# A change to a kernel

A Trainium2 kernel in raw Bass. Each change is traced through the code before it is run; then its result is given, and at the end why.

## The inputs

From the reference program:

~~~python
D_MODEL = 1024
BATCH = 1
SEQ = 1024
DEPTH = 1
HEAD_DIM = 64
Q_BLOCK = 128
NSA_HEADS = 8
NSA_KV = 1
NSA_GROUP = NSA_HEADS // NSA_KV
CMP_STRIDE = 16
CMP_LEN = 2 * CMP_STRIDE
CMP_HID = 256
SEL_BLOCK = 64
SEL_TOPK = 8
NSA_WINDOW = 512
SB_HEADS = 4
SWA_HEADS = 4
SWA_KV = 2
SWA_GROUP = SWA_HEADS // SWA_KV
SWA_WINDOW = 128
N_EXPERTS = 16
N_GROUPS = 4
EXPERTS_PER_GROUP = N_EXPERTS // N_GROUPS
TOP_K = 2
D_EXPERT = D_MODEL // 2
MOE_BLOCK = 512
N_BRANCH = 3
EPS = 1e-6
NEG = -1e30
BIG = 1e30
A_WIDTH = NSA_HEADS * HEAD_DIM
B_WIDTH = SB_HEADS * HEAD_DIM
C_WIDTH = SWA_HEADS * HEAD_DIM
IN_WIDTHS = (A_WIDTH, 6 * NSA_KV * HEAD_DIM, 3 * NSA_HEADS, 3 * B_WIDTH, C_WIDTH, 2 * SWA_KV * HEAD_DIM, N_BRANCH * D_MODEL)
N_IN = sum(IN_WIDTHS)
kernel_name = "hybrid_nsa_stickbreak_swa_moe"
f32 = jnp.float32
_drawn_inputs = setup_inputs
def setup_inputs(seed: int = 0) -> dict:
    key = jax.random.key(seed)
    ks = jax.random.split(key, 27)
    nrm = lambda k, shape, s: jax.random.normal(k, shape, f32) * s
    L, D, HD = DEPTH, D_MODEL, HEAD_DIM
    return {
        "x": nrm(ks[0], (BATCH, SEQ, D), 1.0),
        "c": nrm(ks[1], (BATCH, D), 1.0),
        "w_ada": nrm(ks[2], (L, D, 6 * D), 0.5 * D ** -0.5),
        "b_ada": nrm(ks[3], (L, 6 * D), 0.02),
        "g_norm_mix": 1.0 + nrm(ks[4], (L, D), 0.02),
        "g_norm_moe": 1.0 + nrm(ks[5], (L, D), 0.02),
        "w_in": nrm(ks[6], (L, D, N_IN), D ** -0.5),
        "cmp_pe_k": nrm(ks[7], (L, CMP_LEN, HD), 0.02),
        "cmp_w1_k": nrm(ks[8], (L, CMP_LEN * HD, CMP_HID), (CMP_LEN * HD) ** -0.5),
        "cmp_w2_k": nrm(ks[9], (L, CMP_HID, HD), CMP_HID ** -0.5),
        "cmp_pe_v": nrm(ks[10], (L, CMP_LEN, HD), 0.02),
        "cmp_w1_v": nrm(ks[11], (L, CMP_LEN * HD, CMP_HID), (CMP_LEN * HD) ** -0.5),
        "cmp_w2_v": nrm(ks[12], (L, CMP_HID, HD), CMP_HID ** -0.5),
        "nsa_q_gain": 1.0 + nrm(ks[13], (L, HD), 0.02),
        "nsa_k_gain": 1.0 + nrm(ks[14], (L, 3, HD), 0.02),
        "swa_q_gain": 1.0 + nrm(ks[15], (L, HD), 0.02),
        "swa_k_gain": 1.0 + nrm(ks[16], (L, HD), 0.02),
        "swa_sinks": nrm(ks[17], (L, SWA_HEADS), 1.0),
        "w_branch_a": nrm(ks[18], (L, A_WIDTH, D), A_WIDTH ** -0.5),
        "w_branch_b": nrm(ks[19], (L, B_WIDTH, D), B_WIDTH ** -0.5),
        "w_branch_c": nrm(ks[20], (L, C_WIDTH, D), C_WIDTH ** -0.5),
        "w_out": nrm(ks[21], (L, D, D), D ** -0.5),
        "w_router": nrm(ks[22], (D, N_EXPERTS), D ** -0.5),
        "router_bias": nrm(ks[23], (N_EXPERTS,), 0.01),
        "w_exp_gate": nrm(ks[24], (L, N_EXPERTS, D, D_EXPERT), D ** -0.5),
        "w_exp_up": nrm(ks[25], (L, N_EXPERTS, D, D_EXPERT), D ** -0.5),
        "w_exp_down": nrm(ks[26], (L, N_EXPERTS, D_EXPERT, D), D_EXPERT ** -0.5),
    }
def setup_inputs(seed=0):
    import zlib
    import numpy as np
    out = dict(_drawn_inputs(seed))
    spreads = {}
    factors = {'g_norm_mix': 6.001,
     'g_norm_moe': 2.734,
     'cmp_pe_k': 8.0,
     'cmp_w2_k': 2.855,
     'cmp_pe_v': 8.0,
     'nsa_q_gain': 8.0,
     'nsa_k_gain': 8.0,
     'swa_q_gain': 6.429,
     'swa_k_gain': 6.577,
     'swa_sinks': 187.451}
    for name, (base, spread) in spreads.items():
        noise = np.random.default_rng([zlib.crc32(name.encode()), seed]).standard_normal(out[name].shape)
        drawn = base * np.exp(spread * noise) if base else spread * noise
        out[name] = __import__('jax').numpy.asarray(drawn.astype(out[name].dtype))
    for name, factor in factors.items():
        out[name] = (out[name] * factor).astype(out[name].dtype)
    return out
~~~

## The kernel

This version passes the check below. Parts that the changes do not touch are left out, as marked.

~~~python
from contextlib import ExitStack
import numpy as np
import concourse.bass as bass
from concourse import mybir
ALU = mybir.AluOpType
ACT = mybir.ActivationFunctionType
AX = mybir.AxisListType
F32 = mybir.dt.float32
F32R = mybir.dt.float32r
BF16 = mybir.dt.bfloat16
I32 = mybir.dt.int32
U32 = mybir.dt.uint32
P = 128
BANK = 512
HD = 64
EPS = 1e-6
MASKED = -1e30
NSA_H, SB_H, SWA_H = 8, 4, 4
CMP_STRIDE, CMP_LEN, CMP_HID = 16, 32, 256
SEL_BLOCK, SEL_TOPK, NSA_WINDOW = 64, 8, 512
N_GROUPS = 4
ROW_POS, ROW_SEL, AUG = 64, 96, 112
# ... lines 23 to 25 left out
NAMES = ("x", "c", "w_ada", "b_ada", "g_norm_mix", "g_norm_moe", "w_in", "cmp_pe_k", "cmp_w1_k", "cmp_w2_k", "cmp_pe_v",
# ... lines 27 to 32 left out
        self.eng, self.sem, self.n = eng, sem, 0
# ... lines 34 to 38 left out
def hybrid_trunk(nc, x, c, w_ada, b_ada, g_norm_mix, g_norm_moe, w_in, cmp_pe_k, cmp_w1_k, cmp_w2_k, cmp_pe_v,
                 cmp_w1_v, cmp_w2_v, nsa_q_gain, nsa_k_gain, swa_q_gain, swa_k_gain, swa_sinks, w_branch_a,
                 w_branch_b, w_branch_c, w_out, w_router, router_bias, w_exp_gate, w_exp_up, w_exp_down, out):
    _, T, D = x.shape
    NT, NK = T // P, D // P
# ... lines 44 to 46 left out
    NSEL = T // SEL_BLOCK
# ... lines 48 to 54 left out
    x2d = x.rearrange("b t d -> (b t) d")
# ... lines 56 to 59 left out
    with ctx:
# ... lines 61 to 66 left out
        def sem(name):
            return ctx.enter_context(nc.semaphore(name))
# ... lines 69 to 95 left out
        row_sets = [sb(f"rows{i}", [P, P]) for i in range(2)]
        rows, pe_rows = row_sets[0][0:9 * NK, :], row_sets[1][0:CMP_LEN, :]
        cols = sb("cols", [P, 9 * NK])
        mod = sb("mod", [P, 4 * NK])
        cond = sb("cond", [P, NK])
# ... lines 101 to 107 left out
        psum = ctx.enter_context(nc.psum_tensor("psum", [P, 8, BANK], F32))
        gain_q8, gain_sq8 = sb("gain_q8", [P, 1]), sb("gain_sq8", [P, 1])
        G_Q, G_KC, G_KS, G_KW, G_SQ, G_SK = (gain[:, i:i + 1] for i in range(6))
        SQ, SSX = 0, 16
        mod_a, mod_b = mod[:, 0:NK], mod[:, NK:2 * NK]
        mod_a2, mod_b2 = mod[:, 2 * NK:3 * NK], mod[:, 3 * NK:4 * NK]
        xt = [bc[:, i * D:(i + 1) * D] for i in range(NT)]
        x_junk = tmp[:, 2 * D:3 * D]
        tok = [tmp[:, i * 768:(i + 1) * 768] for i in range(2)]
        sq = tmp[:, 1536:2048]
        gm_bias = tmp[:, 3 * D:4 * D]
        kvcT = tmp[:, 2048:3072]
        blk = part_of(3, 0, 2048).rearrange("p (l j) -> p l j", l=CMP_LEN)
        tmp_gh, tmp_ge = tmp[0:NC, 2048:2560], tmp[0:NC, 2560:3072]
        tmp_gk = tmp[:, 1024:1152].rearrange("p (c m) -> p c m", c=2)
        tmp_gv = tmp[:, 1152:1408].rearrange("p (c m) -> p c m", c=2)
        small_in, gain_in, x_in = sem("small_in"), sem("gain_in"), [sem(f"x_in{i}") for i in range(NT)]
        w_in_slot = [sem(f"w_in_slot{i}") for i in range(5)]
        ada_ok, ada_read = sem("ada_ok"), sem("ada_read")
        tables = sem("tables")
        act_own, dve_own, pool_own = sem("act_own"), sem("dve_own"), sem("pool_own")
        rowsT, cond_e, cond_ok = sem("rowsT"), sem("cond_e"), sem("cond_ok")
        mod_ok = sem("mod_ok")
        x_sq, x_rstd, x_norm, xT_full, hT_dve, hT_act = (sem(s) for s in (
            "x_sq", "x_rstd", "x_norm", "xT_full", "hT_dve", "hT_act"))
        acc_full, acc_act, acc_dve = sem("acc_full"), sem("acc_act"), sem("acc_dve")
        squared, reduced, rstd_ok, tok_ok, tokT_full, tokT_dve, tokT_act = (sem(s) for s in (
            "squared", "reduced", "rstd_ok", "tok_ok", "tokT_full", "tokT_dve", "tokT_act"))
        cmp_dve, cmp_act, cmp_pe, kcmp_rstd = (sem(s) for s in ("cmp_dve", "cmp_act", "cmp_pe", "kcmp_rstd"))
        BLK, GELU_IN, GELU_OK, HID_OK, KCMP_TOK, KCMP_OK = range(1, 7)
        GELU_E, KCMP_SQ = range(1, 3)
# ... lines 139 to 145 stand in the diff
            return gm_bc[:, r % 2 * BANK:(r % 2 + 1) * BANK]
        def ada_slot(i):
            a = (kv if i == 3 else bc)[:, 0:SLOT].rearrange("p (k n) -> p k n", k=NK) if i >= 3 else slot(i)
            return a
        def heads_bank(r, i):
            return psum[:, (2 * (r % 2) if r >= NT else 0) + i, :]
        TOKCH = [(C_Q, A_W), (C_KV, 6 * HD + 3 * NSA_H), (C_VB, B_W + C_W), (C_KC, C_W)]
        loads = []
        for s in (1, 0):
            for h in range(2):
                loads.append([(ada_slot, wada[:, :, s * D + h * BANK:s * D + (h + 1) * BANK])])
        for c0, w in TOKCH:
            loads.append([(lambda i, w=w: slot(i, w=w), win[:, :, c0:c0 + w])])
        loads.append([(slot, win[:, :, C_QB:C_QB + 2 * B_W])])
        for h in range(2):
            l0 = h * CMP_LEN // 2
            loads.append([(lambda i, a=a: slot(i, k=16)[a * HD:(a + 1) * HD, :, :],
                           w.rearrange("o (l d) n -> d (o l) n", d=HD)[:, l0:l0 + 16, :])
                          for a, w in enumerate((cmp_w1_k, cmp_w1_v))])
        for s in (4, 3, 2, 5):
            for h in range(2):
                loads.append([(ada_slot, wada[:, :, s * D + h * BANK:s * D + (h + 1) * BANK])])
        L_SC, L_TOK, L_QKB, L_W1, L_ADA2, L_OUT = 0, 4, 8, 9, 11, 19
        HOME = [0, 1, 2, 3, 0, 1, 0, 1, 2, 0, 1, 2, 4, 2, 4, 2, 4, 2, 4]
        ORDER = [0, 1, 2, 3, 4, 5, 11, 12, 13, 14, 6, 15, 16, 17, 7, 18, 8, 9, 10]
        def slot_of(i):
            return HOME[i]
        slot_n = [[] for _ in range(5)]
        w_count = [0] * L_OUT
        for i in ORDER:
            s = slot_of(i)
            w_count[i] = 16 * len(loads[i]) + (w_count[slot_n[s][-1]] if slot_n[s] else 0)
# ... lines 178 to 183 left out
        def prev_of(i):
            s = slot_n[slot_of(i)]
            return s[s.index(i) - 1] if s.index(i) else None
        def wait_load(eng, i):
            eng.wait_ge(w_in_slot[slot_of(i)], w_count[i])
        def wait_used(eng, i):
            if i < L_TOK:
                eng.wait_ge(turned, i + 1)
            elif i <= L_QKB:
                eng.wait_ge(acc_full, NT * (i - L_TOK + 1))
            elif i < L_ADA2:
# ... lines 195 to 211 left out
        for n in range(NT):
# ... lines 213 to 218 left out
            for i, (kind, h, lo) in enumerate(order):
                slots.append(dict(n=n, i=i, unit=dict(kind=kind, h=h, n=n, lo=lo), ride=None, extra=[]))
            for h, i in enumerate((6, 9, 12, 15)):
# ... lines 222 to 227 left out
        before = None
        for q, s in enumerate(slots):
# ... lines 230 to 292 left out
        def wait_scores_read(eng, i):
# ... lines 294 to 296 left out
            elif u["kind"] == "sb":
                eng.wait_ge(sb_z, u["n"] * SB_H + u["h"] + 1)
            elif u["kind"] == "swa":
# ... lines 300 to 306 left out
        def evacuate_groups(eng, u, parity):
            for j, g in enumerate(u["groups"]):
# ... lines 309 to 313 left out
                if u["kind"] == "sel":
                    src = bank[ROW_SEL:AUG, 0:P].unsqueeze(1).to_broadcast([NSEL, NSA_H, P])
                    dst = qaT[ROW_SEL:AUG, u["n"], :, :]
                elif u["kind"] == "out":
                    src, dst = bank, heads[:, (u["n"] * 2 + j) * BANK:(u["n"] * 2 + j + 1) * BANK]
                else:
                    if u["v"] >= 2:
                        eng.wait_ge(pv_done, u["v"] - 1)
                    src, dst = bank[:, 0:w], probT[u["v"] % 2][:, 4 * j * P:4 * j * P + w]
                if parity == 0:
                    ins = nc.scalar.activation(dst, src, ACT.Copy)
                else:
                    ins = nc.vector.tensor_copy(dst, src)
# ... lines 327 to 383 left out
        wout_in = w_in_slot[0:2]
# ... lines 385 to 412 left out
        w_part, w_left = sb("w_part", [P, 2 * NT, 3], BF16), sb("w_left", [P, 2 * NT])
        iota_p, iota_b = swa_bias[:, 0, 0:P], swa_bias[:, 1, 0:N_BLK]
        slot_part = swa_bias[:, 2, 0:N_BLK]
        hot_p = bc[:, 6 * D:7 * D].bitcast(BF16).rearrange("p (a s) -> p a s", a=2 * NT)
        hot_b = bc[:, 4 * D:4 * D + 256].bitcast(BF16).rearrange("p (a b) -> p a b", a=2 * NT)
        hot_t = bc[:, 4 * D + 256:4 * D + 768].bitcast(BF16).rearrange("p (a c b) -> p a c b", a=2 * NT, c=2)
        hot_w = bc[:, 7 * D:7 * D + 768].bitcast(BF16).rearrange("p (a c b) -> p a c b", a=2 * NT, c=3)
        score_ok, plan_dve, plan_pe, routing_tables = (sem(s) for s in ("score_ok", "plan_dve", "plan_pe", "routing_tables"))
        CHOSEN, DEST, HOT, HOT_2, SLOT_IDX, HOT_W, SLOT_W = range(1, 8)
        RANK, SLOT_FULL, SLOT_W_FULL = range(1, 4)
        xs = kv[:, 2 * D:3 * D]
        xs_hi, xs_lo = (kv_r[:, i * D:(i + 1) * D].rearrange("p (k t) -> p k t", k=NK) for i in (3, 4))
        aT_hi, aT_lo = (kv_r[:, 5 * D + i * BANK:5 * D + (i + 1) * BANK].rearrange("p (k t) -> p k t", k=4) for i in range(2))
        silu_g, act_a = bc[:, 4 * D:4 * D + BANK], bc[:, 4 * D + BANK:5 * D]
        y_sb = bc[:, 5 * D:6 * D]
        ew_hi = [heads_r[:, 0:SLOT], heads_r[:, SLOT:2 * SLOT], bc_r[:, 0:SLOT]]
        def ew_lo(e, i):
            return part_of(3 * (e % 2) + i, r=1)
        def w_raw(e, i):
            return part_of(3 * (e % 2) + i)
        def as_k(w, i):
            return w.rearrange("p (k n) -> p k n", k=(NK, NK, 4)[i])
        expert_w = [sem(f"expert_w{i}") for i in range(6)]
        xs_in, xsT_half, xsT_full, xs_hi_ok, xs_lo_ok = (sem(s) for s in (
            "xs_in", "xsT_half", "xsT_full", "xs_hi_ok", "xs_lo_ok"))
        w_hi_ok, w_lo_ok = sem("w_hi_ok"), sem("w_lo_ok")
        gate_full, up_full, silu_ok, a_ok, aT_full, aT_hi_ok, aT_lo_ok, y_full, y_scaled, y_gated, y_out = (
            sem(s) for s in ("gate_full", "up_full", "silu_ok", "a_ok", "aT_full", "aT_hi_ok", "aT_lo_ok", "y_full", "y_scaled",
                             "y_gated", "y_out"))
        in_idx_ok, w_cur_ok, w_lo_pool, y_free = sem("in_idx_ok"), sem("w_cur_ok"), sem("w_lo_pool"), sem("y_free")
# ... lines 443 to 448 stand in the diff
            def load(i):
                p = prev_of(i)
                if p is not None:
# ... lines 452 to 469 stand in the diff
                if i == L_ADA2 + 1:
                    sp.wait_ge(xT_full, 4)
                load(i)
            sp.wait_ge(ada_read, 5)
            sp.dma_start(gab_dram, gab[:, 0:2 * D]).then_inc(gab_out, 16)
            def load_gate(g):
                hf, m, b = gate_of(g)
                sp.dma_start(gate_w[g % 2], win[:, :, C_MERGE + b * D + m * P:C_MERGE + b * D + (m + 1) * P]
                             ).then_inc(gate_in[g % 2], 16)
            sp.wait_ge(cmp_pe, HID_FULL)
            for g in range(2):
                load_gate(g)
            sp.dma_start(wr[:, :, :], w_router.rearrange("(k p) e -> p k e", p=P)).then_inc(wr_in, 16)
            sp.dma_start(rbias[:, :], router_bias.partition_broadcast(P)).then_inc(wr_in, 16)
            for g in range(N_GATE):
                hf, m, b = gate_of(g)
                sp.wait_ge(z_ok, g + 1)
                sp.dma_start(z_dram[m, :, (2 * b + hf) * BANK:(2 * b + hf + 1) * BANK], z_stage[g % 2]).then_inc(z_out[g % 2], 16)
                if g + 2 < N_GATE:
                    load_gate(g + 2)
                if g == 0:
                    sp.dma_start(xn_dram[T:T + P, :], x2d[0:P, :]).then_inc(spare_out, 16)
                    sp.dma_start(out2d[T:T + P, :], x2d[0:P, :]).then_inc(spare_out, 16)
            def load_branch(m):
                for w, k0, k1 in ((w_branch_a, 0, 4), (w_branch_b, 4, 6), (w_branch_c, 6, 8)):
                    sp.dma_start(branch_w(m)[:, k0:k1, :], w.rearrange("l (k p) n -> p (l k) n", p=P)[:, :, m * P:(m + 1) * P]
                                 ).then_inc(branch_in[m % 2], 16)
            def load_wout(h):
                sp.dma_start(wout_raw[h].rearrange("p (k n) -> p k n", k=NK),
                             w_out.rearrange("l (k p) n -> p (l k) n", p=P)[:, :, h * BANK:(h + 1) * BANK]).then_inc(wout_in[h], 16)
# ... lines 500 to 521 left out
            def load_rows(n):
                sp.dma_start(xr[n % 3], x2d[n * P:(n + 1) * P, :]).then_inc(xr_in[n % 3], 16)
# ... lines 524 to 532 left out
                sp.dma_start(xn_dram[(n - 1) * P:n * P, :], xn2).then_inc(xn2_out, 16)
                sp.dma_start(out2d[(n - 1) * P:n * P, :], x1[(n - 1) % 2]).then_inc(x1_out[(n - 1) % 2], 16)
            sp.wait_ge(out_full, 2 * NT)
            load_expert(0, 1)
            for i in range(3):
                load_expert(1, i)
            sp.wait_ge(plan_dve, DEST)
            for e in range(2, NE):
                b_next = sp.value_load(plan_i[0:1, NE + e - 1:NE + e], min_val=1, max_val=N_BLK - 1)
                for i, read in enumerate((gate_full, up_full, y_full)):
                    sp.wait_ge(read, b_next + 1)
                    sp.nop().then_inc(sp_go, 1)
                    load_expert(e, i)
        @block.gpsimd
        def _(pool):
            one = Chain(pool, pool_own)
            one(pool.memset(ident[:, :], 0.0))
            one(pool.affine_select(out=ident[:, :], in_=ident[:, :], compare_op=ALU.not_equal, fill=1.0, base=0,
                                   pattern=[[-1, P]], channel_multiplier=1))
            one(pool.tensor_copy(identb[:, :], ident[:, :]))
            one(pool.memset(gain[ROW_POS:ROW_SEL, 0:1], 8.0))
            one(pool.memset(ones_f[:, :], 1.0))
            pool.memset(half[:, :], -0.5).then_inc(tables, 1)
            for i, g in enumerate((nsa_q_gain, nsa_k_gain[:, 0, :], nsa_k_gain[:, 1, :], nsa_k_gain[:, 2, :],
                                   swa_q_gain, swa_k_gain)):
                for lo in ((0,) if i < 4 else (0, HD)):
                    pool.dma_start(gain[lo:lo + HD, i:i + 1], g.rearrange("o d -> d o")).then_inc(gain_in, 16)
            for a, g in enumerate((cmp_w2_k, cmp_w2_v)):
                pool.dma_start(w2[:, a, :, :], g.rearrange("o (c p) d -> p (o c) d", p=P)).then_inc(gain_in, 16)
            def row_scale(n):
                pool.wait_ge(x_sq, n + 1)
# ... lines 564 to 574 stand in the diff
            for s in range(4 * NT):
                if s + 2 < NT:
                    if s:
                        pool.wait_ge(rstd_ok, s)
                    row_scale(s + 2)
                    pool.wait_ge(x_rstd, s + 3)
                ng = (NSA_H, 2, SWA_H, 2)[s // NT]
                m, r = stp[:, 8:8 + ng], stp[:, 16:16 + ng]
                pool.wait_ge(reduced, s + 1)
                if s:
                    pool.wait_ge(tok_ok, s)
                one(pool.tensor_scalar(m, st[:, SQ:SQ + ng], 1.0 / HD, EPS, ALU.mult, ALU.add))
                pool.tensor_tensor(r, m, half[:, 0:ng], ALU.pow).then_inc(rstd_ok, 1)
            pool.wait_ge(rstd_ok, 4 * NT)
            for t, base, step, mult in ((tri_causal, 0, -1, 1), (tri_low, -1, 1, -1), (tri_strict, -1, -1, 1)):
                one(pool.memset(t[:, :], 0.0))
                one(pool.affine_select(out=t[:, :], in_=t[:, :], compare_op=ALU.is_ge, fill=MASKED, base=base,
                                       pattern=[[step, P]], channel_multiplier=mult))
            one(pool.memset(stair[:, :], 0.0))
            one(pool.affine_select(out=stair[:, :], in_=stair[:, :], compare_op=ALU.is_ge, fill=MASKED,
                                   base=16 * 56 - (CMP_LEN - 1), pattern=[[-CMP_STRIDE, 120]], channel_multiplier=1))
            one(pool.iota(swa_bias[:, 0, :], pattern=[[-1, 2 * P]], base=P, channel_multiplier=1,
                          allow_small_or_imprecise_dtypes=True))
            for h in reversed(range(SWA_H)):
                one(pool.tensor_scalar(swa_bias[:, h, :], swa_bias[:, 0, :], -alibi_slope(h), 0.0, ALU.mult, ALU.add))
            for h in range(SWA_H):
                one(pool.affine_select(out=swa_bias[:, h, :], in_=swa_bias[:, h, :], compare_op=ALU.is_ge,
                                       fill=MASKED, base=P, pattern=[[-1, 2 * P]], channel_multiplier=1))
                one(pool.affine_select(out=swa_bias[:, h, :], in_=swa_bias[:, h, :], compare_op=ALU.is_ge,
                                       fill=MASKED, base=-1, pattern=[[1, 2 * P]], channel_multiplier=-1))
            for k in (kwinT, kslcT):
# ... lines 606 to 622 left out
            pool.iota(stp[:, 30:31], pattern=[[0, 1]], base=0, channel_multiplier=1,
                      allow_small_or_imprecise_dtypes=True).then_inc(tables, 1)
            pool.wait_ge(tables, 3)
# ... lines 626 to 630 left out
            for m, r in enumerate(rides):
# ... lines 632 to 670 left out
                pool.wait_ge(y_gated, j + 1)
                pool.nop().then_inc(pool_go, 1)
                pool.indirect_dma_start(out2d, bass.IndirectOffsetOnAxis(ap=out_idx[:, 0:1], axis=0), y_sb, None,
                                        compute_op=ALU.add).then_inc(y_out, 16)
            def expert_weights_rest(e):
                pool.wait_ge(w_hi_ok, 6 * e + 6)
                pool.tensor_tensor(ew_lo(e, 2)[:, SLOT // 2:SLOT], w_raw(e, 2)[:, SLOT // 2:SLOT], ew_hi[2][:, SLOT // 2:SLOT].bitcast(F32),
                                   ALU.subtract).then_inc(w_lo_pool, 1)
            pool.wait_ge(plan_dve, SLOT_IDX)
            gather(slice(2, 3), 1)
            pool.nop().then_inc(y_free, 1)
            n_blk = pool.value_load(plan_i[0:1, 2 * NE:2 * NE + 1], min_val=NE, max_val=N_BLK - 1)
            pool.wait_ge(xs_in, 16)
            pool.wait_ge(xsT_full, 2)
            gather(slice(3, 4), 2)
            b_next = 0
            for e in range(NE):
                b_e, b_next = b_next, pool.value_load(plan_i[0:1, NE + e + 1:NE + e + 2], min_val=1, max_val=N_BLK - 1)
                expert_weights_rest(e)
                with pool.Fori(b_e, b_next) as j:
                    add_rows(j)
                    pool.wait_ge(xs_in, j * 16 + 32)
                    pool.wait_ge(xsT_full, j + 3)
                    gather(bass.ds(j + 4, 1), j + 3)
                    pool.wait_ge(y_out, j * 16 + 16)
                    pool.nop().then_inc(y_free, 1)
            add_rows(n_blk)
            pool.wait_ge(xs_in, n_blk * 16 + 32)
            pool.wait_ge(y_out, n_blk * 16 + 16)
            pool.nop().then_inc(pool_go, 1)
# ... lines 701 to 706 stand in the diff
            def row_square(n):
                act.wait_ge(x_in[n], 16)
                if n:
                    act.wait_ge(x_sq, n)
                act.activation(x_junk, xt[n], ACT.Square, accum_out=st[:, SSX + n:SSX + n + 1]).then_inc(x_sq, 1)
            def tokens_out_act(m):
                act.wait_ge(xT_full, m + 1)
                act.wait_ge(mod_ok, 1)
                for k in range(4, 8):
                    ins = act.activation(hT[:, k, m * P:(m + 1) * P], psum[:, 1 if m == 1 else 3, (k - 4) * P:(k - 3) * P], ACT.Identity,
                                         bias=mod_b[:, k:k + 1], scale=mod_a[:, k:k + 1])
                ins.then_inc(hT_act, 1)
            row_square(0)
            row_square(1)
            tokens_out_act(0)
            act.wait_ge(gain_in, 16 * 10)
            act.wait_ge(tables, 2)
            for s in range(4 * NT + 1):
                ch, n = divmod(s, NT)
                a = psum[:, 4 + s % 3, :]
                if s + 2 < NT:
                    row_square(s + 2)
                if s + 1 < NT:
                    tokens_out_act(s + 1)
                if s < 4 * NT:
                    act.wait_ge(acc_full, s + 1)
                    if s:
                        act.wait_ge(reduced, s)
                    if ch == 0:
                        act.activation(sq[:, 0:A_W], a[:, 0:A_W], ACT.Square).then_inc(squared, 1)
                    elif ch == 1:
# ... lines 738 to 743 left out
                    elif ch == 2:
# ... lines 745 to 749 left out
                if s:
# ... lines 751 to 758 left out
                    elif pch == 1:
                        act.activation(kslcT[0:HD, ts], b1[0:HD, 0:P], ACT.Copy, scale=G_KS[0:HD, :])
                        ins = act.activation(kwinT[0:HD, ts], b1[0:HD, P:2 * P], ACT.Copy, scale=G_KW[0:HD, :])
                    elif pch == 2:
# ... lines 763 to 807 left out
            for q, s in enumerate(slots):
                u = s["unit"]
                if u:
# ... lines 811 to 814 left out
                    src = score_buf(u)[:, 0:w]
                    col = {"win": 0, "slc": NSA_H, "swa": 2 * NSA_H}[k] + u["h"]
                    if k == "swa":
                        src = swa_s[u["h"] % 2][:, 0:w]
                        act.activation(sink_e[:, u["h"]:u["h"] + 1], sink[:, u["h"]:u["h"] + 1], ACT.Exp,
                                       bias=negm[:, q % 4:q % 4 + 1])
                    act.activation(prob[q % 2][:, 0:w], src, ACT.Exp, bias=negm[:, q % 4:q % 4 + 1],
# ... lines 822 to 859 left out
                elif 0 <= q - SPLIT0 - (NT - 1) < 2:
# ... lines 861 to 901 left out
            def expert_weights_hi(e, b_e):
                for i, read in enumerate((gate_full, up_full, y_full)):
# ... lines 904 to 924 left out
                b_e, b_next = b_next, act.value_load(plan_i[0:1, NE + e + 1:NE + e + 2], min_val=1, max_val=N_BLK - 1)
                if e:
                    expert_weights_hi(e, b_e)
                with act.Fori(b_e, b_next) as j:
                    act.wait_ge(gate_full, j + 2)
                    act.activation(silu_g, psum[:, 0, :], ACT.Silu).then_inc(silu_ok, 1)
                    act.wait_ge(aT_full, j * 2 + 1)
                    act.activation(aT_hi[:, 0:2, :], psum[:, 4, 0:2 * P].rearrange("p (k t) -> p k t", k=2),
                                   ACT.Copy).then_inc(aT_hi_ok, 1)
                    act.wait_ge(aT_full, j * 2 + 2)
                    act.activation(aT_hi[:, 2:4, :], psum[:, 7, 0:2 * P].rearrange("p (k t) -> p k t", k=2),
                                   ACT.Copy).then_inc(aT_hi_ok, 1)
                    act.wait_ge(xsT_full, j + 3)
                    expert_tokens_hi()
        @block.vector
        def _(dve):
            own = Chain(dve, dve_own)
            dve.wait_ge(rowsT, 1)
            own(dve.tensor_copy(peT[:, :], psum[:, 7, P:P + CMP_LEN]))
            dve.tensor_copy(cols[:, :], psum[:, 7, 0:9 * NK]).then_inc(cond_ok, 1)
            dve.wait_ge(cond_e, 1)
            own(dve.tensor_scalar(cond[:, :], cond[:, :], 1.0, None, ALU.add))
            own(dve.reciprocal(cond[:, :], cond[:, :]))
            dve.tensor_tensor(cond[:, :], cond[:, :], cols[:, 0:NK], ALU.mult).then_inc(cond_ok, 1)
            dve.wait_ge(cond_ok, 2)
            def scale_shift(a, b, sc, sh, b_sc, b_sh, g):
                own(dve.scalar_tensor_tensor(a, sc, 1.0, cols[:, (3 + b_sc) * NK:(4 + b_sc) * NK], ALU.add, ALU.add))
                own(dve.tensor_tensor(a, a, cols[:, g * NK:(g + 1) * NK], ALU.mult))
                return dve.tensor_tensor(b, sh, cols[:, (3 + b_sh) * NK:(4 + b_sh) * NK], ALU.add)
            def ada_row(r, k):
# ... lines 955 to 965 stand in the diff
            def ada_result(u):
                dve.wait_ge(turned, 4 + u + 1)
                if u == 3:
                    scale_shift(mod_a2, mod_b2, psum[:, 7, 0:NK], psum[:, 7, NK:2 * NK], 4, 3, 2).then_inc(ada_read, 1)
                elif u >= 4:
                    dve.wait_ge(bias_in, 32)
                    hs = slice(u % 2 * BANK, (u % 2 + 1) * BANK)
                    v, b = (ga_bc[:, hs], ga_bc[:, hs]) if u < 6 else (gm_bc[:, hs], gm_bias[:, hs])
                    dve.tensor_tensor(v, psum[:, 7, :], b, ALU.add).then_inc(ada_read, 1)
            def row_norm(n):
                dve.wait_ge(x_rstd, n + 1)
                dve.tensor_scalar(xt[n], xt[n], stp[:, n:n + 1], None, ALU.mult).then_inc(x_norm, 1)
            def tokens_out_dve(m):
                dve.wait_ge(xT_full, m + 1)
                for k in range(4):
                    ins = dve.tensor_scalar(hT[:, k, m * P:(m + 1) * P], psum[:, 0 if m == 1 else 2, k * P:(k + 1) * P],
                                            mod_a[:, k:k + 1], mod_b[:, k:k + 1], ALU.mult, ALU.add)
                ins.then_inc(hT_dve, 1)
            for i in range(2):
                q8 = tok[i][:, 0:NSA_H * (HD + 1)].rearrange("p (h a) -> p h a", h=NSA_H)
# ... lines 986 to 1004 stand in the diff
                pch, m = divmod(r, NT)
                ts = slice(m * P, (m + 1) * P)
                b0 = heads_bank(r, 0)
                dve.wait_ge(tokT_full, r + 1)
                if pch == 0:
                    ins = dve.tensor_scalar(qaT[0:ROW_POS + 1, m, 0:4, :], b0[0:ROW_POS + 1, :].rearrange("p (h t) -> p h t", h=4),
                                            gain_q8[0:ROW_POS + 1, :], None, ALU.mult)
                elif pch == 1:
                    ins = dve.tensor_copy(kvcT[:, ts], b0[:, 0:P])
                elif pch == 2:
                    ins = dve.tensor_scalar(qcT[:, 0, ts], b0[:, 0:P], gain_sq8[:, :], None, ALU.mult)
                else:
                    ins = dve.tensor_scalar(kcT[:, 0, ts], b0[:, 0:P], G_SK, None, ALU.mult)
                ins.then_inc(tokT_dve, 1)
            for s in range(4 * NT + 1):
                ch, n = divmod(s, NT)
                a = psum[:, 4 + s % 3, :]
                if s + 2 < NT:
                    row_norm(s + 2)
                if s + 1 < NT:
                    tokens_out_dve(s + 1)
                if s < 4 * NT:
                    ng = (NSA_H, 2, SWA_H, 2)[ch]
                    dve.wait_ge(squared, s + 1)
                    if s:
                        dve.wait_ge(rstd_ok, s)
                    dve.tensor_reduce(st[:, SQ:SQ + ng], sq[:, 0:ng * HD].rearrange("p (g d) -> p g d", d=HD),
                                      AX.X, ALU.add).then_inc(reduced, 1)
                if s:
                    evacuate(s - 1)
                if s < 4 * NT:
# ... lines 1036 to 1043 left out
                    elif ch == 1:
# ... lines 1045 to 1048 left out
                    elif ch == 2:
# ... lines 1050 to 1060 left out
                for u, k in ada_rows(s):
                    ada_row(4 + u, k)
# ... lines 1063 to 1110 left out
            dve.wait_ge(tables, 3)
# ... lines 1112 to 1126 left out
            def gather_output(n, what):
# ... lines 1128 to 1134 left out
                elif what == "win" or what == "slc":
# ... lines 1136 to 1173 left out
            for q, s in enumerate(slots):
# ... lines 1175 to 1252 left out
                elif 0 <= q - SPLIT0 - NT < 2:
# ... lines 1254 to 1349 left out
            def first_best(dst, src, tmp_, mx, w):
                own(dve.tensor_reduce(mx, src, AX.X, ALU.max))
                own(dve.tensor_tensor(tmp_, src, b3(mx, w), ALU.is_ge))
# ... lines 1353 to 1389 left out
            for j, oh in enumerate((oh1, oh2)):
# ... lines 1391 to 1401 left out
            for c, v in enumerate((tile_row, tok_rest)):
# ... lines 1403 to 1407 left out
            for j, oh in enumerate((oh1, oh2)):
# ... lines 1409 to 1445 left out
            dve.wait_ge(plan_pe, SLOT_W_FULL)
            dve.tensor_reduce(slot_w[:, 2:N_BLK + 2], psum[:, 4, 0:3 * N_BLK].rearrange("p (c b) -> p b c", c=3), AX.X,
                              ALU.add).then_inc(plan_dve, 1)
            expert_tokens_lo(0)
            expert_weights_lo(0, range(3, 5))
            dve.wait_ge(plan_dve, DEST)
            n_blk = dve.value_load(plan_i[0:1, 2 * NE:2 * NE + 1], min_val=NE, max_val=N_BLK - 1)
            dve.wait_ge(plan_dve, SLOT_W)
            dve.nop().then_inc(a_ok, 1)
            b_next = 0
            for e in range(NE):
                b_e, b_next = b_next, dve.value_load(plan_i[0:1, NE + e + 1:NE + e + 2], min_val=1, max_val=N_BLK - 1)
                if e:
                    expert_weights_lo(e)
                with dve.Fori(b_e, b_next) as j:
                    expert_out(j)
                    dve.wait_ge(silu_ok, j + 1)
                    dve.wait_ge(up_full, j + 2)
                    for c in range(2):
                        cs = slice(c * 2 * P, (c + 1) * 2 * P)
                        dve.tensor_tensor(act_a[:, cs], silu_g[:, cs], psum[:, 1, cs], ALU.mult).then_inc(a_ok, 1)
                    for c in range(2):
                        dve.wait_ge(aT_hi_ok, j * 2 + c + 1)
                        ins = dve.tensor_tensor(aT_lo[:, 2 * c:2 * c + 2, :],
                                                psum[:, (4, 7)[c], 0:2 * P].rearrange("p (k t) -> p k t", k=2),
                                                aT_hi[:, 2 * c:2 * c + 2, :].bitcast(F32), ALU.subtract)
                    ins.then_inc(aT_lo_ok, 1)
                    expert_tokens_lo(j + 1)
            expert_out(n_blk)
        @block.tensor
        def _(pe):
# ... lines 1477 to 1487 stand in the diff
                                    start=True, stop=True)
                ins.then_inc(turned, 1)
            def ada_rows_bc(r):
                pe.wait_ge(ada_ok, r + 1)
                pe.wait_ge(ada_read, r - 8 + 1)
                pe.matmul(psum[:, 7, :], ones_f[:, :], ada_acc(r), start=True, stop=True).then_inc(turned, 1)
            def turn_tokens(n):
                pe.wait_ge(x_norm, n + 1)
                if n >= 2:
                    pe.wait_ge(hT_dve, n)
                    pe.wait_ge(hT_act, n)
                for k in range(NK):
                    ins = pe.transpose(psum[:, (0 if n == 1 else 2) + k // 4, (k % 4) * P:(k % 4 + 1) * P], xt[n][:, k * P:(k + 1) * P],
                                       ident[:, :])
                ins.then_inc(xT_full, 1)
            pe.wait_ge(tables, 1)
            pe.wait_ge(small_in, 96)
# ... lines 1505 to 1513 stand in the diff
                t = tok[r % 2]
                pe.wait_ge(tok_ok, r + 1)
                done = r if r <= NT else r - 1
                if done > 0:
                    pe.wait_ge(tokT_dve, done)
                    pe.wait_ge(tokT_act, done)
                b = [heads_bank(r, i) for i in range(2)]
                if ch == 0:
                    for h in range(NSA_H):
                        ins = pe.transpose(b[h // 4][0:HD + 1, (h % 4) * P:(h % 4 + 1) * P],
                                           t[:, h * (HD + 1):(h + 1) * (HD + 1)], ident[:, :])
                elif ch == 1:
                    pe.transpose(b[0][:, 0:P], t[:, 0:P], ident[:, :])
                    for i in range(2):
                        ins = pe.transpose(b[1][0:HD, i * P:(i + 1) * P], t[:, P + i * HD:P + (i + 1) * HD],
                                           ident[:, :])
                else:
                    for i in range(2):
                        ins = pe.transpose(b[i][:, 0:P], t[:, i * P:(i + 1) * P], ident[:, :])
                ins.then_inc(tokT_full, 1)
            for s in range(4 * NT + 1):
                ch, n = divmod(s, NT)
                if s < 4 * NT:
                    w = TOKCH[ch][1]
                    if s < NT:
                        pe.wait_ge(hT_dve, s + 1)
                        pe.wait_ge(hT_act, s + 1)
                    if n == 0:
                        wait_load(pe, L_TOK + ch)
                    if s >= 3:
                        pe.wait_ge(squared, s - 2)
                        pe.wait_ge(tok_ok, s - 2)
                    for k in range(NK):
                        mm = pe.matmul(psum[:, 4 + s % 3, 0:w], hT[:, k, n * P:(n + 1) * P],
                                       slot(slot_of(L_TOK + ch))[:, k, 0:w], start=(k == 0), stop=(k == NK - 1))
# ... lines 1549 to 1553 left out
                for u in range(8):
                    if ada_last(u) + 1 == s:
                        (ada_columns if u < 4 else ada_rows_bc)(4 + u)
            def pair_columns(s):
# ... lines 1558 to 1564 left out
                for k in range(NK):
                    mm = pe.matmul(psum[:, 4 + s % 3, :], slot(slot_of(L_QKB))[:, k, cc * P:(cc + 1) * P],
# ... lines 1567 to 1576 left out
            for l in range(CMP_LEN):
                w = slot(slot_of(L_W1 + l // 16), k=16)
# ... lines 1579 to 1603 left out
            pe.wait_ge(tables, 3)
            pe.wait_ge(cmp_dve, KCMP_OK)
            def scores(u):
# ... lines 1607 to 1630 left out
                for c0 in range(0, w, BANK):
# ... lines 1632 to 1638 left out
                    for j, (m, c) in enumerate(masks):
                        mm = pe.matmul(b[:, c:c + P], identb[:, :], m[:, :], start=False, stop=(j == len(masks) - 1))
                mm.then_inc(s_full, 1)
            def transposes(u):
                k, n = u["kind"], u["n"]
                if k == "cmp":
                    pe.wait_ge(cmp_pok, n + 1)
                    src = cmp_p
                elif k == "sel":
                    pe.wait_ge(sel_ok, n + 1)
                elif k == "out":
                    pe.wait_ge(o_read, 5 * n + 5)
                    src = o_tok
                elif k == "sb":
                    pe.wait_ge(pb_ok, n * SB_H + u["h"] + 1)
                    src = prob_b
                else:
                    pe.wait_ge(p_ok, u["slot"] + 1)
                    src = prob[u["slot"] % 2]
                for j, g in enumerate(u["groups"]):
# ... lines 1659 to 1661 left out
                    for c, t in enumerate(blocks):
                        if k == "sel":
                            ins = pe.transpose(bank[0:AUG, 0:P], sel[:, :], ident[:, :])
                        else:
                            ins = pe.transpose(bank[:, c * P:(c + 1) * P], src[:, t * P:(t + 1) * P], ident[:, :])
                    ins.then_inc(t_full, 1)
            def values(u):
# ... lines 1669 to 1674 left out
                elif k == "win" and n and h == 0:
                    pe.wait_ge(o_read, 5 * n - 2)
                elif k == "slc" and h == 0:
                    pe.wait_ge(o_read, 5 * n + 1)
                elif k in ("sb", "swa") and h == 0:
# ... lines 1680 to 1687 left out
                for j in range(u["nb"]):
# ... lines 1689 to 1691 left out
                    elif k == "swa":
# ... lines 1693 to 1698 left out
            def gate_matmuls(q):
# ... lines 1700 to 1713 left out
                elif c == 1:
# ... lines 1715 to 1728 left out
            for q, s in enumerate(slots):
# ... lines 1730 to 1776 left out
            for i, m in enumerate((mod_a2, mod_b2)):
# ... lines 1778 to 1917 left out
~~~

## The check

Each version is built for the chip and then run in the instruction-level simulator with its race detector on. The run must end, and the outputs must be finite and agree with the reference within bounds. A version can fail by a data race, a semaphore race, a deadlock, NaN or inf, wrong values, a read of memory that it has not written, or a refusal by the build. The simulator fills memory that was never written with NaN and refuses most reads of bytes that still belong to an earlier tile.

## Change 1, to the kernel above

~~~diff
--- before.py
+++ after.py
@@ -139,7 +139,8 @@
         HID_FULL, GELT_FULL, KCMP_FULL, KCMPT_FULL = range(1, 5)
         mod2_ok = sem("mod2_ok")
         turned, bias_in = sem("turned"), sem("bias_in")
-        K_DVE = 5
+        ada_half_in, ada_direct = sem("ada_half_in"), sem("ada_direct")
+        K_PE = (2, 3)
         def ada_acc(r):
             if r < 4:
                 return kv[:, 4 * D + r * BANK:4 * D + (r + 1) * BANK]
@@ -443,6 +444,7 @@
         wge, wue, wde = (w.rearrange("l e (k p) n -> (l e) p k n", p=P) for w in (w_exp_gate, w_exp_up, w_exp_down))
         spare_out = sem("spare_out")
         pool_go, sp_go = sem("pool_go"), sem("sp_go")
+        vectors = ((c, NK), (g_norm_mix, NK), (g_norm_moe, NK))
         block = ctx.enter_context(nc.Block())
         @block.sync
         def _(sp):
@@ -452,18 +454,13 @@
                     wait_used(sp, p)
                 for place, src in loads[i]:
                     sp.dma_start(place(slot_of(i)), src).then_inc(w_in_slot[slot_of(i)], 16)
-            for r, (src, n) in enumerate(((c, NK), (g_norm_mix, NK), (g_norm_moe, NK))):
-                sp.dma_start(rows[r * NK:(r + 1) * NK, :], src.rearrange("o (k p) -> (o k) p", p=P)).then_inc(small_in, 16)
-            sp.dma_start(rows[3 * NK:9 * NK, :], b_ada.rearrange("o (k p) -> (o k) p", p=P)).then_inc(small_in, 16)
-            for a, g in enumerate((cmp_pe_k, cmp_pe_v)):
-                sp.dma_start(pe_rows[:, a * HD:(a + 1) * HD], g.rearrange("o l d -> (o l) d")).then_inc(small_in, 16)
-            for n in range(2):
-                sp.dma_start(xt[n], x2d[n * P:(n + 1) * P, :]).then_inc(x_in[n], 16)
-            for i in ORDER[0:4]:
+            for i in ORDER[0:3]:
                 load(i)
-            wait_load(sp, 2)
+            place, src = loads[3][0]
+            sp.dma_start(place(slot_of(3))[:, 0:4, :], src[:, 0:4, :]).then_inc(ada_half_in, 16)
+            sp.dma_start(place(slot_of(3))[:, 4:NK, :], src[:, 4:NK, :]).then_inc(w_in_slot[slot_of(3)], 16)
+            sp.dma_start(xt[1], x2d[P:2 * P, :]).then_inc(x_in[1], 16)
             load(ORDER[4])
-            wait_load(sp, 3)
             for n in range(2, NT):
                 sp.dma_start(xt[n], x2d[n * P:(n + 1) * P, :]).then_inc(x_in[n], 16)
             for i in ORDER[5:]:
@@ -564,11 +561,13 @@
                 m = stp[:, n:n + 1]
                 one(pool.tensor_scalar(m, st[:, SSX + n:SSX + n + 1], 1.0 / D, EPS, ALU.mult, ALU.add))
                 pool.tensor_tensor(m, m, half[:, 0:1], ALU.pow).then_inc(x_rstd, 1)
-            for n in range(2):
-                row_scale(n)
-                pool.wait_ge(x_rstd, n + 1)
+            row_scale(0)
+            pool.wait_ge(x_rstd, 1)
             pool.memset(heads[ROW_POS:ROW_SEL, :], 0.0).then_inc(tables, 1)
-            wait_load(pool, 3)
+            pool.wait_ge(tables, 2)
+            row_scale(1)
+            pool.wait_ge(x_rstd, 2)
+            wait_load(pool, L_TOK)
             pool.dma_start(ga_bc[:, :], b_ada[0, 2 * D:3 * D].partition_broadcast(P)).then_inc(bias_in, 16)
             pool.dma_start(gm_bias, b_ada[0, 5 * D:6 * D].partition_broadcast(P)).then_inc(bias_in, 16)
             pool.wait_ge(tables, 2)
@@ -701,6 +700,12 @@
         @block.scalar
         def _(act):
             own = Chain(act, act_own)
+            for r, (src, n) in enumerate(vectors):
+                act.dma_start(rows[r * NK:(r + 1) * NK, :], src.rearrange("o (k p) -> (o k) p", p=P)).then_inc(small_in, 16)
+            act.dma_start(rows[3 * NK:9 * NK, :], b_ada.rearrange("o (k p) -> (o k) p", p=P)).then_inc(small_in, 16)
+            for half_i, g in enumerate((cmp_pe_k, cmp_pe_v)):
+                act.dma_start(pe_rows[:, half_i * HD:(half_i + 1) * HD], g.rearrange("o l d -> (o l) d")).then_inc(small_in, 16)
+            act.dma_start(xt[0], x2d[0:P, :]).then_inc(x_in[0], 16)
             act.wait_ge(rowsT, 1)
             act.wait_ge(cond_ok, 1)
             act.activation(cond[:, :], cols[:, 0:NK], ACT.Exp, scale=-1.0).then_inc(cond_e, 1)
@@ -955,11 +960,16 @@
                 i = r if r < 4 else L_ADA2 + r - 4
                 acc, w = ada_acc(r), ada_slot(slot_of(i))[:, k, :]
                 if k == 0:
-                    wait_load(dve, i)
+                    if r == 3:
+                        dve.wait_ge(ada_half_in, 16)
+                    else:
+                        wait_load(dve, i)
                     if r >= 6:
                         dve.wait_ge(turned, r - 1)
                     own(dve.tensor_scalar(acc, w, cond[:, k:k + 1], None, ALU.mult))
-                elif k < (K_DVE if r < 4 else NK) - 1:
+                elif k < NK - 1:
+                    if r == 3 and k == 4:
+                        wait_load(dve, i)
                     own(dve.scalar_tensor_tensor(acc, w, cond[:, k:k + 1], acc, ALU.mult, ALU.add))
                 else:
                     dve.scalar_tensor_tensor(acc, w, cond[:, k:k + 1], acc, ALU.mult, ALU.add).then_inc(ada_ok, 1)
@@ -986,19 +996,23 @@
                 for h in range(NSA_H):
                     own(dve.memset(q8[:, h, HD:HD + 1], alibi_slope(SWA_H + h)))
             for r in range(4):
-                for k in range(K_DVE):
-                    ada_row(r, k)
-                if r < 2:
+                for k in range(NK):
+                    if k not in K_PE:
+                        ada_row(r, k)
+                if r == 0:
                     row_norm(r)
                 if r == 1:
                     dve.wait_ge(tables, 2)
                     dve.wait_ge(gain_in, 16 * 10)
                     own(dve.tensor_scalar(gain_q8[0:ROW_SEL, :], G_Q[0:ROW_SEL, :], HD ** -0.5, None, ALU.mult))
                     own(dve.tensor_scalar(gain_sq8[:, :], G_SQ, HD ** -0.5, None, ALU.mult))
+            dve.wait_ge(ada_direct, 1)
+            own(dve.scalar_tensor_tensor(mod_a, psum[:, 6, 0:NK], 1.0, cols[:, 4 * NK:5 * NK], ALU.add, ALU.add))
+            own(dve.tensor_tensor(mod_b, psum[:, 6, NK:2 * NK], cols[:, 3 * NK:4 * NK], ALU.add))
+            row_norm(1)
             dve.wait_ge(turned, 4)
-            own(dve.tensor_copy(mod[:, 0:2 * NK], psum[:, 7, 2 * NK:4 * NK]))
             own(dve.tensor_tensor(mod[:, 0:2 * NK], mod[:, 0:2 * NK], psum[:, 7, 0:2 * NK], ALU.add))
-            scale_shift(mod_a, mod_b, mod_a, mod_b, 1, 0, 1).then_inc(mod_ok, 1)
+            dve.tensor_tensor(mod_a, mod_a, cols[:, NK:2 * NK], ALU.mult).then_inc(mod_ok, 1)
             dve.wait_ge(mod_ok, 1)
             tokens_out_dve(0)
             def evacuate(r):
@@ -1477,11 +1491,16 @@
             def ada_columns(r):
                 c = r % 4 * 4
                 if r < 4:
-                    wait_load(pe, r)
+                    if r == 3:
+                        pe.wait_ge(ada_half_in, 16)
+                    else:
+                        wait_load(pe, r)
                     for j in range(4):
-                        for k in range(K_DVE, NK):
-                            pe.matmul(psum[:, 7, 16 + c + j:17 + c + j], ada_slot(slot_of(r))[:, k, j * P:(j + 1) * P], cond[:, k:k + 1],
-                                      start=(k == K_DVE), stop=(k == NK - 1))
+                        for k in K_PE:
+                            ins = pe.matmul(psum[:, 6, c + j:c + j + 1], ada_slot(slot_of(r))[:, k, j * P:(j + 1) * P],
+                                            cond[:, k:k + 1], start=(k == K_PE[0]), stop=(k == K_PE[-1]))
+                    if r == 3:
+                        ins.then_inc(ada_direct, 1)
                 pe.wait_ge(ada_ok, r + 1)
                 for j in range(4):
                     ins = pe.matmul(psum[:, 7, c + j:c + j + 1], ada_acc(r)[:, j * P:(j + 1) * P], ones_f[:, 0:1],
@@ -1505,9 +1524,10 @@
             pe.transpose(psum[:, 7, 0:9 * NK], rows[:, :], ident[0:9 * NK, 0:9 * NK])
             pe.transpose(psum[:, 7, P:P + CMP_LEN], pe_rows[:, :], ident[0:CMP_LEN, 0:CMP_LEN]).then_inc(rowsT, 1)
             pe.wait_ge(cond_ok, 2)
-            for r in range(4):
+            for r in range(3):
                 ada_columns(r)
             turn_tokens(0)
+            ada_columns(3)
             turn_tokens(1)
             def transpose_heads(r):
                 ch = r // NT
~~~

### Trace

1. The hunks in order.
- Names: `K_DVE = 5` goes. `ada_half_in`, `ada_direct` and `K_PE = (2, 3)` arrive.
- `vectors` lists the three row vectors.
- SP: the small loads, `xt[0]` and two `wait_load` throttles leave. Load 3 is split in halves over `kv[:, 0:SLOT]`. `xt[1]` follows.
- Pool: `row_scale(0)`, `heads` memset, a `tables` wait, `row_scale(1)`. The bias DMAs now wait for load 4.
- ACT: issues six small DMAs and `xt[0]`.
- DVE `ada_row`: half wait for r = 3, and new k bounds.
- DVE loop: skips k = 2, 3, moves `row_norm(1)`, and combines PSUM banks 6 and 7 into `mod`.
- PE `ada_columns`: k = 2, 3 go to bank 6, columns 0 to 15.
- PE order: `turn_tokens(0)` precedes `ada_columns(3)`.

2. Small loads. Three vectors, one `b_ada` and two `pe_rows` give 6 × 16 = 96, which meets `pe.wait_ge(small_in, 96)`. A total over all six is safe in any completion order. `xt[0]` signals `x_in[0]` from ACT and `xt[1]` signals `x_in[1]` from SP, 16 each. The Trainium skill's DMA page makes a plain copy from ACT legal. The name `half_i` leaves the tile `half` alone.

3. Load 3. `HOME[3]` is 3, and no other entry of `HOME` is 3. `loads[3]` has one pair, so `w_count[3]` is 16. The first half puts 16 on `ada_half_in`; the second puts 16 on `w_in_slot[3]`. They have separate semaphores, so a mixture of early increments cannot meet either wait. Readers at r = 3: DVE k = 0, 1 after `ada_half_in`; PE k = 2, 3 after `pe.wait_ge(ada_half_in, 16)`; DVE k = 4 to 7 after `wait_load(dve, i)` at `k == 4`. Every chunk is covered.

4. Do the removed SP waits guard any overwrite? `load(ORDER[4])` is load 4 in slot 0, previous load 0. `wait_used` waits for `turned` ≥ 1. The PE raises it after its bank 6 matmuls of r = 0, after `ada_ok` ≥ 1 and after the bank 7 matmuls, so both readers of slot 0 are finished. Loads 5 and 11 likewise wait for 2 and 3. The loads of `xt[2:]` fill other rows of `bc`, while load 3 is in `kv`. The old waits covered arrival only, not consumption, so they could not have protected live slot data.

5. The split of the sum. DVE runs k = 0, 1, 4, 5, 6, 7: k = 0 initialises, the `elif k < NK - 1` branch adds 1, 4, 5, 6, and k = 7 raises `ada_ok`. PE adds 2 and 3. All eight appear once. Rows r ≥ 4 use the same branches for a full range, as before. Whether a left-out line still names `K_DVE` is not visible.

6. Bank 6 accumulation. For each j, `start` is at k = 2 and `stop` at k = 3, on the same column c + j. The next j's start clears bits over the whole bank, but the Trainium skill's PSUM page says it clears bits, not data, and the earlier group is already complete. For r = 0 the columns are 0 to 3, r = 1 4 to 7, r = 2 8 to 11, r = 3 12 to 15. No column is left unwritten before the DVE reads `[0:16]`.

7. Is one `ada_direct` increment enough for all four r? It is attached to the last matmul of r = 3. The skill's TensorE page says matmuls complete in program order, so earlier columns are complete as well. After it PE writes bank 7 and then banks 0 and 1 for `turn_tokens(1)`. Bank 6 is next written at s = 2, behind `pe.wait_ge(hT_dve, 3)`; the DVE signals that after its two bank 6 reads, each closed by `own`. No collision.

8. Arithmetic. Before: a = (sc + 1 + cols[4NK:5NK]) × cols[NK:2NK], b = sh + cols[3NK:4NK]. Now `mod_a` takes bank 6 columns 0 to 7 plus 1 plus `cols[4 * NK:5 * NK]`, `mod_b` columns 8 to 15 plus `cols[3 * NK:4 * NK]`, then both add bank 7, then `mod_a` is multiplied by `cols[NK:2 * NK]`. Loads run s = 1 (scale) then s = 0 (shift), matching that order. Every instruction has at most one PSUM input. The in-place steps are separated by `own`, and `mod_b` is complete before `mod_ok` rises.

9. Bank 7. The DVE reads it after `turned` ≥ 4. The next PE write is `ada_columns(4)`, whose matmuls wait for `ada_ok` ≥ 5, produced later on the DVE. During r = 0 to 2 the DVE does not read that bank. Closed.

10. Can the new order cycle? ACT needs `rowsT`, then raises `x_sq` 1 from `x_in[0]`. Pool's `row_scale(0)` raises `x_rstd` 1, then the memset makes `tables` 2. DVE: row 0, `row_norm(0)`, row 1, `tables` 2, rows 2 and 3, then `ada_direct`. PE: columns 0 to 2, `turn_tokens(0)` with `x_norm` 1, already given by `row_norm(0)`, then `ada_columns(3)`: direct matmuls before its `ada_ok` 4 wait. DVE proceeds to `row_norm(1)`, which needs `x_rstd` 2 and hence `x_in[1]`, whose DMA SP issues without a wait before it. PE then meets `x_norm` 2. No cycle.

11. Pool. Does `half` reach `row_scale(0)` finished? `x_sq` 1 follows `rowsT`, which follows PE's `tables` ≥ 1, raised by that memset. `tables` then goes to 2 after the `x_rstd` wait, in order, and 3 remains behind another wait. `wait_load(pool, L_TOK)` wants `w_in_slot[0]` ≥ 32: load 0 gives 16, and load 4 is issued only after load 0 was consumed. Load 4 depends on `turned` 1, which needs `x_rstd` from nothing later in Pool's queue. The bias DMAs only move later, and their reader waits for `bias_in` 32.

12. Token handoff. `turn_tokens(0)` writes banks 2 and 3, and the first reads come after `xT_full` 1 and `mod_ok`. `turn_tokens(1)` writes 0 and 1, so the early readers of token 0 do not collide with it. `xt[1]` is squared by ACT before `x_rstd` 2 allows the in-place normalisation. Closed.

13. Weighing. No fault follows from the printed lines. The riskiest new access is the DVE read of bank 6, a bank shared with the token accumulators; `dve.wait_ge(ada_direct, 1)` orders the writes before it, and PE's `hT_dve` wait at s = 2 orders the next write after it. The remaining doubt is unprinted lines. The forecast is that the version passes.

Verdict before the run: it passes the check (chance of passing: 90 in 100).

### Result

The version passed the check. It also gave the right result on a Trainium2 chip.

## Why change 1 passed

A near version failed with a data race:

~~~text
RaceCondition: Serialization hazard (Pool instruction with Q7 core 4 writing SBUF partitions 64-79 then Pool instruction with Q7 core 0 writing SBUF partitions 64-79): the earlier instruction is Pool instruction #23 and engine Pool is only synchronized with Pool instructions through #22 when the current instruction issues; two Q7 cores both reading, or both writing, the same 16 SBUF partitions at the same time can corrupt data and hang the Pool engine (seen on trn2 hardware). Make the Pool engine wait for the earlier instruction's completion before it issues the current one.
Earlier instruction:
[cut]
~~~

From that version to this one:

~~~diff
--- before.py
+++ after.py
@@ -563,6 +563,7 @@
                 pool.tensor_tensor(m, m, half[:, 0:1], ALU.pow).then_inc(x_rstd, 1)
             row_scale(0)
+            pool.wait_ge(x_rstd, 1)
             pool.memset(heads[ROW_POS:ROW_SEL, :], 0.0).then_inc(tables, 1)
-            pool.wait_ge(x_rstd, 1)
+            pool.wait_ge(tables, 2)
             row_scale(1)
             pool.wait_ge(x_rstd, 2)
~~~

The tightest place is Pool's sequence around the `heads` memset. `row_scale(0)` ends with a `pow` on `m = stp[:, n:n + 1]`, whose operand starts at partition 0, so Q7 core 4 writes partitions 64-79. `pool.memset(heads[ROW_POS:ROW_SEL, :], 0.0)` starts at partition 64, and cores are counted from the operand's start, so core 0 writes 64-79.

The message supplies the rule: two Q7 cores writing the same 16 partitions need a completion wait between them. The Trainium skill's GPSIMD page adds that consecutive Pool instructions are no barrier between cores.

The near version issued the memset directly after `row_scale(0)` and placed `pool.wait_ge(x_rstd, 1)` after it. Its message names core 4 and then core 0 on 64-79, with Pool synchronized only through #22; the earlier instruction, #23, is likely that `pow`. This version puts the wait before the memset.

The reverse pair, the memset and then `row_scale(1)`, is closed by the added `pool.wait_ge(tables, 2)`. The first 1 on `tables` comes from the `half` memset, so the value 2 needs the `heads` memset complete. No run of a version lacking only this second wait is shown.

The trace in hindsight. The forecast was right. Step 4 is wrong in one word: the loads of `xt[2:]` fill other column ranges of `bc`, not other rows, since `xt[i]` is `bc[:, i * D:(i + 1) * D]`. Step 11 came nearest to the deciding place: it notes that `tables` reaches 2 "after the `x_rstd` wait, in order". It treats that as a matter of counts and never compares the start partitions 0 and 64, so the Q7 hazard on partitions 64-79 stays untested. Step 13 ranks the bank 6 read as riskiest; its closure by `ada_direct` and by `hT_dve` at 3 holds on recount, as do the 96 of step 2 and the 32 of step 11. Step 5 left open whether an unprinted line still names `K_DVE`; the passing build and run settle that nothing harmful remains there.

To carry over. When a change moves a Pool instruction whose operand starts at another partition than its neighbours, count the Q7 cores from each start. Check for a completion wait on both sides wherever different cores touch the same 16 partitions.
